# A change to a kernel

A Trainium2 kernel in Tile. Each change is traced through the code before it is run; then its result is given, and at the end why.

## The inputs

From the reference program:

~~~python
D_MODEL = 2048
BATCH = 1
SEQ = 256
DEPTH = 1
HEAD_DIM = 128
DIL_GROUPS = ((128, 1), (512, 4), (2048, 16))
HEADS_PER_DIL_GROUP = 4
N_HEADS_A = HEADS_PER_DIL_GROUP * len(DIL_GROUPS)
N_HEADS_B = 4
WIDTH_A = N_HEADS_A * HEAD_DIM
WIDTH_B = N_HEADS_B * HEAD_DIM
A_OUT = HEADS_PER_DIL_GROUP * HEAD_DIM
D_IN = 3 * WIDTH_A + 3 * WIDTH_B + 2 * D_MODEL
D_FF = 5632
CONV_WIDTH = 3
PLE_DIM = 256
BLOCK = 128
RMS_EPS = 1e-6
ALIBI_MAX = 8.0
N_Q_HEADS = 16
N_KV_HEADS = 2
HEAD_DIM_2 = 64
Q_PER_KV = N_Q_HEADS // N_KV_HEADS
WINDOW = 128
ATTN_WIDTH = N_Q_HEADS * HEAD_DIM_2
KV_WIDTH = N_KV_HEADS * HEAD_DIM_2
SSM_GROUP = 16
SSM_GROUPS = 32
SSM_WIDTH = SSM_GROUP * SSM_GROUPS
SSM_STATE = 64
DT_MIN = 0.001
DT_MAX = 0.1
IN_COLS = ATTN_WIDTH + 2 * KV_WIDTH + SSM_WIDTH + 2 * D_MODEL
NEG_BIG = -1e30
_drawn_inputs = setup_inputs
def setup_inputs(seed=0):
    out = dict(first_inputs(seed))
    for name, value in second_inputs(seed + 1).items():
        if name != "x":
            out[name + "_2"] = value
    return out
def setup_inputs(seed=0):
    import zlib
    import numpy as np
    out = dict(_drawn_inputs(seed))
    spreads = {}
    factors = {'conv_b': 6.741,
     'attn_norm_g_2': 8.0,
     'b_in_2': 8.0,
     'attn_sinks_2': 8.0,
     'ssm_a_re_2': 64.0,
     'ssm_a_im_2': 64.0,
     'ssm_log_dt_2': 64.0,
     'ssm_b_re_2': 64.0,
     'ssm_b_im_2': 64.0,
     'ssm_c_re_2': 64.0,
     'ssm_c_im_2': 64.0,
     'b_glu_2': 8.0,
     'ffn_norm_g_2': 5.733,
     'conv_b_2': 8.0,
     'final_norm_g_2': 7.775}
    for name, (base, spread) in spreads.items():
        noise = np.random.default_rng([zlib.crc32(name.encode()), seed]).standard_normal(out[name].shape)
        drawn = base * np.exp(spread * noise) if base else spread * noise
        out[name] = __import__('jax').numpy.asarray(drawn.astype(out[name].dtype))
    for name, factor in factors.items():
        out[name] = (out[name] * factor).astype(out[name].dtype)
    return out
~~~

## The kernel

This version passes the check below. Parts that the changes do not touch are left out, as marked.

~~~python
import math
from collections import deque
from contextlib import ExitStack
import numpy as np
import concourse.bass as bass
import concourse.tile as tile
from concourse import mybir
F32 = mybir.dt.float32
F32R = mybir.dt.float32r
BF16 = mybir.dt.bfloat16
I32 = mybir.dt.int32
AF = mybir.ActivationFunctionType
OP = mybir.AluOpType
AX = mybir.AxisListType
PSUM = bass.MemoryType.PSUM
D = 2048
DFF = 5632
EPS = 1e-6
BIG = 3e32
NB = DFF // 512
RAW_BUFS = 4
HL_BUFS = 4
LEAD = 3
T4_BUFS = 25
SLOW_BUDGET = 1.7
DEBT = 4.0
WARM = (4, 2, 3)
FIRST_SIZES = [1, 1, 2, 2, 2]
X_PIECES = {0: [0], 2: [1], 3: [2], 4: [3], 5: [4, 5], 6: [6, 7]}
BG_AT_ONCE = 2
def shape_constants():
    i = np.arange(128)
    d = (i[:, None] - i[None, :]).astype(np.float64)
    blocks = []
    for dil in (1, 4, 16):
        diag = np.where((d >= 0) & (d % dil == 0), d, BIG)
        off = d + 128
        off = np.where((off % dil == 0) & ((off <= 128) if dil == 1 else True), off, BIG)
        blocks += [off, diag]
    tri = (i[:, None] >= i[None, :]).astype(np.float64)
    ones = np.ones((128, 128))
    before = np.where(i[:, None] < i[None, :], 0.0, -1e30)
    neg = np.concatenate([before, np.zeros((128, 128)), before], 1)
    diag2 = np.where(d >= 0, d, BIG)
    off2 = np.where(d < 0, d + 128, BIG)
    par = np.zeros((128, 128))
    par[:, 0] = (i // 16) % 2 == 0
    par[:, 1] = (i // 16) % 2 == 1
    return np.concatenate(blocks + [tri, ones, neg, off2, diag2, np.eye(128), par], 1).astype(np.float32)
C_DIST, C_TRI, C_ONES, C_NEG, C_D2, C_ID, C_PAR = 0, 768, 896, 1024, 1408, 1664, 1792
SLOPES_1 = np.exp2(-8.0 * np.arange(1, 13, dtype=np.float32) / np.float32(12)).astype(np.float32)
SLOPES_2 = np.exp2(-8.0 * np.arange(1, 17, dtype=np.float32) / np.float32(16)).astype(np.float32)
def operand(x):
    return x[:, 0], x[:, 1], x
class Unit:
    def __init__(self, chunks, n, evac, pre=None, turned=False, mid=None, tail=0):
        self.mid, self.tail, self.kept = mid, tail, []
        self.chunks, self.n, self.evac, self.pre, self.turned = chunks, n, evac, pre, turned
        self.kh = 1024 // n if turned else 2
        self.banks = n // 128 if turned else 2
    def matmuls(self, nc, ps, ops, hi, lo, first, end, left):
        nk, n = len(ops), self.n
        if left < self.tail:
            self.kept.append((ops, hi, lo, first, end))
            for t in range(2 if end else 0):
                for x in self.kept:
                    self.products(nc, ps, *x, [(k, t) for k in range(len(x[0]))])
                if t == 0:
                    self.mid(ps)
            return
        order = [(k, t) for k in range(nk) for t in range(self.banks)]
        if end:
            order.sort(key=lambda kt: kt[1])
        half = len(order) // 2
        self.products(nc, ps, ops, hi, lo, first, end, order[:half])
        if self.mid and end:
            self.mid(ps)
        self.products(nc, ps, ops, hi, lo, first, end, order[half:])
    def products(self, nc, ps, ops, hi, lo, first, end, order):
        nk, n = len(ops), self.n
        for k, t in order:
            xh, xl, both = ops[k]
            s = slice(t * 128, t * 128 + 128)
            start, stop = first and k == 0, end and k == nk - 1
            if self.turned:
                nc.tensor.matmul(ps[t], hi[:, k, s], both, start=start, stop=False)
                nc.tensor.matmul(ps[t][:, 0:256], lo[:, k, s], xh, start=False, stop=stop)
            else:
                o = ps[t][:, :n]
                nc.tensor.matmul(o, xl[:, s], hi[:, k, :n], start=start, stop=False)
                nc.tensor.matmul(o, xh[:, s], hi[:, k, :n], start=False, stop=False)
                nc.tensor.matmul(o, xh[:, s], lo[:, k, :n], start=False, stop=stop)
class Prog:
    def __init__(self, tc, ctx, ins, out, tap=None):
        self.tc, self.nc, self.ins, self.out = tc, tc.nc, ins, out
        self.tap = tap or (lambda *a: None)
        pool = lambda name, bufs=1, **k: ctx.enter_context(tc.tile_pool(name=name, bufs=bufs, **k))
        self.p_raw = pool("raw", RAW_BUFS)
        self.p_hl = pool("hl", HL_BUFS)
        self.p_t4 = pool("t4", T4_BUFS)
        self.p_b16 = pool("b16", 2)
        self.p_row = pool("row", 2)
        self.p_sm = pool("sm", 4)
        self.p_c = pool("const", 1)
        self.p_acc = pool("acc", 4, space=PSUM)
        self.p_tp = pool("tp", 2, space=PSUM)
        self.p_ms = pool("ms", 2, space=PSUM)
        self.items = []
        self.fg = deque()
        self.bg = deque()
        self.slow = deque()
        self.born = {}
        self.hs = 0
        self.budget = SLOW_BUDGET
        self.XT = {}
        self.n = 0
        self.pre_dma = {}
    def name(self, s):
        self.n += 1
        return f"{s}_{self.n}"
    def t4(self, shape, dt=F32, name="t"):
        return self.p_t4.tile(shape, dt, name=self.name(name), tag="t4")
    def b16(self, shape, name="b"):
        return self.p_b16.tile(shape, F32, name=self.name(name), tag="b16")
    def sm(self, shape, name="s", dt=F32, bufs=4):
        return self.p_sm.tile(shape, dt, name=self.name(name), tag=f"sm{name}", bufs=bufs)
    def const(self, shape, name, dt=F32):
        return self.p_c.tile(shape, dt, name=name)
    def tp(self, shape):
        return self.p_tp.tile(shape, F32, name=self.name("tp"), tag="tp")
    def ms(self, shape):
        return self.p_ms.tile(shape, F32, name=self.name("ms"), tag="ms")
    def advance(self, q):
        while q:
            try:
                next(q[0])
                return
            except StopIteration:
                q.popleft()
    def job(self, gen):
        self.fg.append(gen)
        self.born[gen] = self.hs
    def charge(self, cost):
        self.budget -= cost
    def stage(self, q, job):
        try:
            self.charge(next(job) or 0)
        except StopIteration:
            q.remove(job)
    def step(self, moved):
        for _ in range(2 if len(self.fg) > 2 else 1):
# ... lines 152 to 165 left out
    def need(self, key):
        while key not in self.XT:
            if self.fg:
                self.advance(self.fg)
            else:
                assert self.bg or self.slow, f"nothing makes {key}"
                self.advance(self.bg or self.slow)
        return self.XT[key]
    def ahead(self, keys):
        moved = False
        for k in keys[self.hs:self.hs + 2]:
            if any(x not in self.XT for x in k):
                self.advance(self.fg)
                moved = True
        return moved
    def wait(self, *keys):
        while any(k not in self.XT for k in keys):
            yield
    def drain(self, q):
        while q:
            self.advance(q)
    def unit(self, w, k0, nk, n0, n, xt, evac, pre=None, sizes=None, turned=False, mid=None, tail=0):
        chunks, c = [], 0
        sizes = list(sizes or [])
        while c < nk:
            m = sizes.pop(0) if sizes else min(2048 // n if turned else 4, nk - c)
            chunks.append((w, k0 + c * 128, m, n0, n, [(xt, c + a) if isinstance(xt, str) else xt[c + a] for a in range(m)]))
            c += m
        self.items.append(Unit(chunks, n, evac, pre, turned, mid, tail))
    def call(self, fn):
        self.items.append(fn)
    def run(self, setup):
# ... lines 198 to 204 left out
        def dma(upto):
            while st["dma"] < min(upto, len(chunks)):
                i = st["dma"]
                w, k0, m, n0, n, _ = chunks[i][2]
                if i in self.pre_dma:
                    self.pre_dma[i]()
                kc = 2 * chunks[i][0].kh
                shape = [128, kc, 2048 // kc]
                raw = self.p_raw.tile(shape, F32, name=f"raw{i}", tag="raw")
                nc.sync.dma_start(raw[:, :m, :n], w[k0:k0 + m * 128, n0:n0 + n].rearrange("(k p) n -> p k n", p=128))
                raws[i] = raw
                st["dma"] += 1
        def split(upto):
            while st["half"] < min(upto, len(halves)):
# ... lines 219 to 223 left out
                hi = self.p_hl.tile([128, kh, 1024 // kh], F32R, name=f"hi{s}", tag="hi")
                lo = self.p_hl.tile([128, kh, 1024 // kh], F32R, name=f"lo{s}", tag="lo")
# ... lines 226 to 233 left out
        for u in self.items:
# ... lines 235 to 240 left out
            for i, c in enumerate(u.chunks):
                _, _, m, _, n, xt = c
                for h in range(0, m, u.kh):
                    ops = [self.need(x) for x in xt[h:h + u.kh]]
                    split(self.hs + 1)
                    if ps is None:
                        ps = [self.p_acc.tile([128, 512], F32, name=self.name("acc"), tag="acc")
# ... lines 248 to 262 left out
    def transpose(self, out, in_):
        n = in_.shape[0]
        self.nc.tensor.transpose(out, in_, self.ident[:n, :n])
    def cols(self, specs, ahead=2, wait=3):
        nc = self.nc
        pend = deque()
        for spec in list(specs) + [None] * ahead:
            if spec is not None:
                rows, dst = spec
                r = self.p_row.tile([128, 128], F32, name=self.name("rows"), tag="rows", bufs=3)
# ... lines 273 to 284 left out
    def row_bcast(self, vec):
        r = self.p_row.tile([128, 512], F32, name=self.name("gb"), tag="gb")
        n = vec.shape[-1]
        self.nc.gpsimd.dma_start(r[:, :n], bass.AP(tensor=vec.tensor, offset=vec.offset, ap=[[0, 128], [1, n]]))
        return r
    def split_to(self, dst, src):
        hi, lo = dst
        self.nc.scalar.activation(hi, src, AF.Copy)
        self.nc.vector.tensor_tensor(lo, src, hi.bitcast(F32), op=OP.subtract)
    def xt_job(self, name, kt0, X, gain=None, nk=4):
        nc = self.nc
        for a0 in range(0, nk, 2):
            m = min(2, nk - a0)
            ps = self.tp([128, 2, 256])
            for a in range(m):
                for t in range(2):
                    self.transpose(ps[:, a, t * 128:(t + 1) * 128], X[:, t, (a0 + a) * 128:(a0 + a + 1) * 128])
            xt = self.t4([128, 2, 2, 256], F32R, name)
            if gain is None:
                self.split_to((xt[:, :m, 0], xt[:, :m, 1]), ps[:, :m])
            else:
                for a in range(m):
                    k = kt0 + a0 + a
                    nc.scalar.activation(xt[:, a, 0], ps[:, a], AF.Copy, scale=gain[:, k:k + 1])
                for a in range(m):
                    k = kt0 + a0 + a
                    nc.vector.scalar_tensor_tensor(xt[:, a, 1], ps[:, a], gain[:, k:k + 1], xt[:, a, 0].bitcast(F32),
                                                   op0=OP.mult, op1=OP.subtract)
            for a in range(m):
                self.XT[name, kt0 + a0 + a] = operand(xt[:, a])
            yield
    def rstd_begin(self, ss):
        v = self.sm([128, 2], "v")
        self.nc.vector.tensor_reduce(v, ss[:, :, 0:3], axis=AX.X, op=OP.add)
        self.nc.vector.tensor_scalar(v, v, 0.5 / D, 0.5 * EPS, op0=OP.mult, op1=OP.add)
        return v
    def rstd(self, ss, v, name, urgent=True, cols=(0, 1)):
        nc = self.nc
        e = nc.vector if urgent else nc.gpsimd
        if len(cols) == 1:
            ss, v = ss[:, cols[0]:cols[0] + 1], v[:, cols[0]:cols[0] + 1]
        n = len(cols)
        nc.vector.scalar_tensor_tensor(v, ss[:, :, 3], 0.5 / D, v, op0=OP.mult, op1=OP.add)
        y = self.sm([128, n], "y", I32)
        e.tensor_scalar(y, v.bitcast(I32), -0.5, float(0x5F3759DF - (1 << 22) - (1 << 31)), op0=OP.mult, op1=OP.add)
        y = y.bitcast(F32)
        out = self.const([128, n], name)
        for it in range(3):
            t = self.sm([128, n], "nt")
            y2 = out if it == 2 else self.sm([128, n], "ny")
            if urgent:
                for c in [slice(c, c + 1) for c in range(n)]:
                    e.scalar_tensor_tensor(t[:, c], y[:, c], v[:, c], y[:, c], op0=OP.mult, op1=OP.mult)
                for c in [slice(c, c + 1) for c in range(n)]:
                    e.scalar_tensor_tensor(y2[:, c], t[:, c], -1.5, y[:, c], op0=OP.add, op1=OP.mult)
            else:
                e.tensor_tensor(t, y, y, op=OP.mult)
                e.tensor_tensor(t, t, v, op=OP.mult)
                e.tensor_scalar(t, t, -1.5, None, op0=OP.add)
                e.tensor_tensor(y2, t, y, op=OP.mult)
            y = y2
        return out
    def square(self, ss, t, j, x):
        junk = self.p_row.tile([128, 512], BF16, name=self.name("junk"), tag="junk", bufs=1)
        self.nc.scalar.activation(junk[:, :x.shape[-1]], x, AF.Square, accum_out=ss[:, t, j:j + 1])
    def rows(self, r):
        p = self.tp([128, 2, 128])
        for t in range(2):
            self.transpose(p[:, t], r[:, t:t + 1].to_broadcast([128, 128]))
        o = self.p_row.tile([128, 2, 128], F32, name=self.name("R"), tag="gb")
        self.nc.scalar.activation(o, p, AF.Copy)
        return o.rearrange("p t n -> p (t n)")[:, None, :].to_broadcast([128, 2, 256])
    def sum_parts(self, o, ps):
        for a in range(2):
            self.nc.scalar.activation(o[:, a], ps[a][:, 256:512], AF.Copy)
        for a in range(2):
            self.nc.vector.tensor_tensor(o[:, a], o[:, a], ps[a][:, 0:256], op=OP.add)
    def evac_scaled(self, ps, rstd, name):
        o = self.t4([128, 2, 512], name=name)
        for t in range(2):
            self.nc.scalar.activation(o[:, t, :], ps[t], AF.Copy, scale=rstd[:, t:t + 1])
        return o
def first_block(P):
    nc, I = P.nc, P.ins
    w_in = I["w_in"][0]
    S = {}
    C = I["shape_consts"]
    tok = lambda ap: ap.rearrange("(t p) n -> p t n", p=128)
    def setup():
        warm = P.t4([128, 2, 512], BF16, name="warm")
        nc.vector.memset(warm, 0.0)
        nc.scalar.preload_act_table_set("natural_log_exp_and_others")
        P.ident = P.const([128, 128], "ident")
        nc.sync.dma_start(P.ident, C[:, C_ID:C_ID + 128])
        def warm_up(n):
            p = P.ms([128, 512])
            for _ in range(n):
                nc.tensor.matmul(p, warm[:, 0, :128], warm[:, 1], start=True, stop=True)
        warm_up(WARM[0])
        S["x"] = P.b16([128, 2, D], "x")
        S["ss0"] = P.const([128, 2, 4], "ss0")
        P.g_mix = P.const([128, 16], "g_mix")
        r = P.p_row.tile([128, 128], F32, name=P.name("rows"), tag="rows", bufs=3)
        nc.sync.dma_start(r[:16], I["g_mix_pre"].rearrange("o (r c) -> (o r) c", c=128))
        p = P.tp([128, 16])
        P.transpose(p, r[:16])
        nc.vector.tensor_copy(P.g_mix, p)
        P.job(x_job())
        warm_up(WARM[1])
        def before_first():
            P.advance(P.fg)
            warm_up(WARM[2])
        P.items.insert(0, before_first)
    def load_x(dst, n0, n):
        nc.sync.dma_start(dst[:, :, n0:n0 + n], tok(I["x"][0])[:, :, n0:n0 + n])
    def x_piece(i):
        for j in X_PIECES[i]:
            load_x(S["x"], 256 * j, 256)
    P.pre_dma = {i: (lambda i=i: x_piece(i)) for i in X_PIECES}
    def x_job():
        for j in range(4):
            xj = S["x"][:, :, j * 512:(j + 1) * 512]
            yield from P.xt_job("u", 4 * j, xj, P.g_mix)
        for j in range(4):
            for t in range(2):
                P.square(S["ss0"], t, j, S["x"][:, t, j * 512:(j + 1) * 512])
            yield
        r = P.XT["rstd"] = P.rstd(S["ss0"], P.rstd_begin(S["ss0"]), "rstd0", urgent=False)
        P.XT["rstdq"] = P.const([128, 2], "rstdq")
        nc.vector.tensor_scalar(P.XT["rstdq"], r, 1.0 / math.sqrt(128.0), None, op0=OP.mult)
        yield
        S["cB"] = P.t4([128, 640], name="cB")
        nc.sync.dma_start(S["cB"], C[:, C_TRI:C_TRI + 640])
        S["cA"] = P.t4([128, 768], name="cA")
        nc.sync.dma_start(S["cA"], C[:, C_DIST:C_DIST + 768])
        P.slow.append(columns())
        yield
    def columns():
        rows = lambda ap: ap.rearrange("o (r c) -> (o r) c", c=128)
        P.g_ffn = P.const([128, 16], "g_ffn")
        P.cw1 = P.const([128, 4, 88], "cw1")
        cw = I["conv_w"][0].rearrange("w (r c) -> w r c", c=128)
        specs = [(rows(I["g_ffn_pre"]), P.g_ffn)] + [(cw[w], P.cw1[:, w]) for w in range(3)]
        specs.append((rows(I["conv_b"]), P.cw1[:, 3]))
        yield from P.cols(specs + second_columns(P))
        nc.vector.tensor_scalar(P.bq, P.bq, 0.125, None, op0=OP.mult)
    def alloc_heads(key, how):
        def go():
            S[key] = how()
        return go
    def rows(q):
        if ("R", q) not in S:
            S["R", q] = P.rows(P.need("rstdq" if q else "rstd"))
        return S["R", q]
    def qk(key, n0, q, sizes=None):
        def evac(ps, i):
            o = S[key][:, 2 * i:2 * i + 2]
            P.sum_parts(o, ps)
            def job():
                nc.vector.tensor_tensor(o, o, rows(q), op=OP.mult)
                if i:
                    P.XT[key] = True
                yield
            P.job(job())
        def both(ps):
            for i in range(2):
                evac(ps[2 * i:2 * i + 2], i)
        if sizes:
            P.unit(w_in, 0, 16, n0, 512, "u", both, sizes=sizes, turned=True)
        else:
            for i in range(2):
                P.unit(w_in, 0, 16, n0 + 256 * i, 256, "u", lambda ps, i=i: evac(ps, i), turned=True)
    def vv(key, n0):
        def evac(ps):
            for t in range(2):
                nc.scalar.activation(S[key][:, t], ps[t], AF.Copy, scale=P.need("rstd")[:, t:t + 1])
            P.XT[key] = True
        P.unit(w_in, 0, 16, n0, 512, "u", evac)
    def heads4(name):
        return P.t4([128, 4, 256], name=name)
    def stick(h):
        yield from P.wait("qb", "kb")
        q, k, cB = S["qb"], S["kb"], S["cB"]
        tri, ones, neg = cB[:, 0:128], cB[:, 128:256], cB[:, 256:640]
# ... lines 469 to 471 left out
        z = P.ms([128, 384])
        nc.tensor.matmul(z[:, 0:256], k[:, h, 0:128], q[:, h, :], start=True, stop=True)
        nc.tensor.matmul(z[:, 256:384], k[:, h, 128:256], q[:, h, 128:256], start=True, stop=True)
        buf = P.t4([128, 2, 384], name="stick")
# ... lines 476 to 491 left out
        yield
        yield from P.wait("vb")
        v = S["vb"]
        o = P.ms([128, 256])
# ... lines 496 to 502 left out
    def start_stick():
        P.bg.extend(stick(h) for h in range(4))
    def dilated(s, qt):
        yield from P.wait(*[f"{c}a{g}" for g in range(3) for c in "qkv"])
        nk = 1 + qt
        n = 3 * nk * 128
# ... lines 509 to 550 left out
    P.setup = setup
    for key, n0 in (("qb", 4608), ("kb", 5120)):
        P.call(alloc_heads(key, lambda key=key: heads4(key)))
# ... lines 554 to 558 left out
    def alloc_A():
        big = [P.b16([128, 4, 1024], "qkv") for _ in range(2)]
        for i, key in enumerate(A_keys):
            buf = big[i // 4][:, i % 4] if i < 8 else P.t4([128, 1024], name=key)
            S[key] = buf.rearrange("p (h t) -> p h t", h=2 if key[0] == "v" else 4)
# ... lines 564 to 566 left out
        n0 = {"q": 0, "k": 1536, "v": 3072}[key[0]] + 512 * g
# ... lines 568 to 570 left out
    def gate_unit(c, j):
        def evac(ps):
            gates[c, j] = P.evac_scaled(ps, P.need("rstd"), "g" + c)
        P.unit(w_in, 0, 16, 6144 + (2048 if c == "b" else 0) + 512 * j, 512, "u", evac)
    def branch(c, j):
        def pre():
            g = gates[c, j]
            nc.scalar.activation(g, g, AF.Sigmoid)
        def evac(ps):
            g = gates[c, j]
            for t in range(2):
                nc.vector.tensor_tensor(g[:, t], g[:, t], ps[t], op=OP.mult)
            if c == "b":
                ga = gates.pop(("a", j))
                nc.vector.tensor_tensor(ga, ga, g, op=OP.add)
                gates.pop(("b", j))
                P.job(P.xt_job("mix", 4 * j, ga))
# ... lines 588 to 598 left out
    def start_out():
        S["ss1"] = P.const([128, 2, 4], "ss1")
        S["ss2"] = P.const([128, 2, 4], "ss2")
        P.h = P.b16([128, 2, D], "h")
        for j in range(4):
            load_x(P.h, 512 * j, 512)
        pe = P.t4([128, 2, 256], name="p")
        nc.gpsimd.dma_start(pe, tok(I["p"][0, 0]))
        P.job(P.xt_job("p", 0, pe, nk=2))
    def out_unit(j):
        def pre():
            S["gb", j] = P.row_bcast(I["g_mix_post"][0, 512 * j:512 * (j + 1)])
# ... lines 611 to 626 left out
        P.unit(I["w_out"][0], 0, 16, 512 * j, 512, "mix", evac, pre)
    def normed(name, rstd, fs, gb, gain):
        def add(i):
            if i < 8:
                f, c = fs(i // 2), slice(256 * (i % 2), 256 * (i % 2) + 256)
                for t in range(2):
                    if i >= 6:
                        nc.vector.tensor_tensor(f[:, t, c], f[:, t, c], gb[:, c], op=OP.mult)
                    hi = P.h[:, t, 256 * i:256 * i + 256]
                    nc.vector.scalar_tensor_tensor(hi, f[:, t, c], rstd[:, t:t + 1], hi, op0=OP.mult, op1=OP.add)
        add(0)
        add(1)
        yield
        yield
        for j in range(4):
            for i, _ in enumerate(P.xt_job(name, 4 * j, P.h[:, :, j * 512:(j + 1) * 512], gain)):
                add(2 * j + i + 2)
                if i == 1 and gain is not None:
                    for t in range(2):
                        P.square(S["ss2"], t, j, P.h[:, t, j * 512:(j + 1) * 512])
                yield
    def norm_job(gb):
        yield from normed("h", S["rstd1"], lambda j: fgs[j], gb, P.g_ffn)
        fgs.clear()
        P.XT["rstd_f"] = P.rstd(S["ss2"], P.rstd_begin(S["ss2"]), "rstd2", urgent=False)
        yield
    P.e = {}
    def e_unit(j):
        def evac(ps):
            P.e[j] = P.t4([128, 2, 512], name="e")
            for t in range(2):
                nc.scalar.activation(P.e[j][:, t], ps[t], AF.Copy)
            P.charge(9)
        P.unit(I["w_ple_in"][0], 0, 2, 512 * j, 512, "p", evac, mid=(lambda ps: P.advance(P.fg)) if j % 2 else None)
# ... lines 661 to 665 left out
    def start_ffn():
        S["f"] = P.b16([128, 2, D], "f")
    def down(ps, j, first, last):
        f = S["f"][:, :, j * 512:(j + 1) * 512]
        for t in range(2):
            if first:
                nc.scalar.activation(f[:, t], ps[t], AF.Copy)
            else:
# ... lines 674 to 676 left out
        if last:
            gb = S.pop(("gb", j))
            if j == 2:
                S["v3"] = P.rstd_begin(S["ss3"])
            if j == 3:
                S["rstd3"] = P.rstd(S["ss3"], S["v3"], "rstd3")
# ... lines 683 to 688 left out
    P.call(lambda: S.__setitem__("ss3", P.const([128, 2, 4], "ss3")))
    ffn(P, I["w_up"][0], I["w_down"][0], "h", lambda: P.need("rstd_f"), lambda: P.cw1, AF.Gelu_apprx_tanh, True, down,
        lambda j: S.__setitem__(("gb", j), P.row_bcast(I["g_ffn_post"][0, 512 * j:512 * (j + 1)])),
        lambda: P.slow.append(P.ssm_params()))
    for j in range(2, 4):
        e_unit(j)
    P.ss_x2 = None
    def ple_unit(j):
        def evac(ps):
            if P.ss_x2 is None:
                P.ss_x2 = P.const([128, 2, 4], "ss4")
            g = P.t4([128, 2, 512], name="ple")
            hj = P.h[:, :, j * 512:(j + 1) * 512]
            e = P.e.pop(j)
            for t in range(2):
                nc.scalar.activation(g[:, t], ps[t], AF.Sigmoid)
                nc.vector.tensor_tensor(g[:, t], g[:, t], e[:, t], op=OP.mult)
                nc.vector.tensor_tensor(hj[:, t], hj[:, t], g[:, t], op=OP.add)
            def job():
                yield from P.xt_job("x2", 4 * j, hj, P.g_attn)
                for t in range(2):
                    P.square(P.ss_x2, t, j, hj[:, t])
                if j == 3:
                    P.XT["rstd_x2"] = P.rstd(P.ss_x2, P.rstd_begin(P.ss_x2), "rstd4", urgent=False)
                yield
            P.job(job())
        P.unit(I["w_ple_gate"][0], 0, 16, 512 * j, 512, "h2", evac)
    for j in range(4):
        ple_unit(j)
def ffn(P, w_up, w_down, xt, rstd, cw, gelu, conv_value, down, last_pre, before_last=None, last_how={}):
    nc = P.nc
    R = {}
    def rows():
        if not R:
            R[0] = P.rows(rstd())
        return R[0]
    def conv(src, dst, f):
        c = cw()
        for a in range(2):
            nc.scalar.activation(dst[:, a], src[:, a], AF.Identity, scale=c[:, 2, f + a:f + a + 1],
                                 bias=c[:, 3, f + a:f + a + 1])
        for a in range(2):
            for w, sh in ((1, 1), (0, 2)):
                nc.vector.scalar_tensor_tensor(dst[:, a, sh:], src[:, a, :256 - sh], c[:, w, f + a:f + a + 1],
                                               dst[:, a, sh:], op0=OP.mult, op1=OP.add)
    def features(ps):
        o = P.t4([128, 2, 2, 256], name="up")
        P.sum_parts(o[:, 0], ps)
        return o
    G = {}
    def gate_evac(b):
        def evac(ps):
            o = features(ps)
            def job():
                src, dst = o[:, 0], o[:, 1]
                nc.vector.tensor_tensor(src, src, rows(), op=OP.mult)
                conv(src, dst, 2 * b)
                yield
                nc.scalar.activation(dst, dst, gelu)
                G[b] = dst
            P.job(job())
        return evac
    def value_evac(b):
        def evac(ps):
            o = features(ps)
            def job():
                g = G.pop(b)
                v = o[:, 0]
                nc.vector.tensor_tensor(v, v, rows(), op=OP.mult)
                if conv_value:
                    conv(v, o[:, 1], 44 + 2 * b)
                    v = o[:, 1]
                    yield
                nc.vector.tensor_tensor(g, g, v, op=OP.mult)
                t = P.t4([128, 2, 2, 256], F32R, "gt")
                P.split_to((t[:, :, 0], t[:, :, 1]), g)
                for a in range(2):
                    P.XT[xt + "g", 2 * b + a] = operand(t[:, a])
                yield
            P.job(job())
        return evac
    def ups(b):
        cols = (0, DFF) if conv_value else (DFF, 0)
        if b == 0:
            P.unit(w_up, 0, 16, cols[0], 512, xt, lambda ps: [gate_evac(i)(ps[2 * i:2 * i + 2]) for i in range(2)], turned=True)
        for i in (2 * b, 2 * b + 1):
            if b:
                P.unit(w_up, 0, 16, cols[0] + 256 * i, 256, xt, gate_evac(i), turned=True)
            P.unit(w_up, 0, 16, cols[1] + 256 * i, 256, xt, value_evac(i), turned=True)
    def downs(b0, b1):
        for j in range(4):
            P.unit(w_down, b0 * 512, 4 * (b1 - b0), 512 * j, 512,
                   [(xt + "g", 4 * b0 + k) for k in range(4 * (b1 - b0))],
                   lambda ps, j=j: down(ps, j, b0 == 0, b1 == NB),
                   (lambda j=j: last_pre(j)) if b1 == NB else None,
                   **(last_how if b1 == NB and j == 3 else {}))
# ... lines 785 to 799 left out
    nc, I = P.nc, P.ins
    rows = lambda ap: ap.rearrange("o (r c) -> (o r) c", c=128)
    P.g_attn = P.const([128, 16], "g_attn")
    P.g_ffn2 = P.const([128, 16], "g_ffn2")
    P.cw2 = P.const([128, 4, 44], "cw2")
    P.bq = P.const([128, 8], "bq")
    P.bu = P.const([128, 4], "bu")
    P.bk = P.const([128, 2], "bk")
    P.dskip = P.const([128, 4], "dskip")
# ... lines 809 to 812 left out
    P.sinks = P.const([128, 16], "sinks")
    P.bv = P.const([128, 128], "bv")
    for dst, src in ((P.sinks, I["attn_sinks_2"][0]), (P.bv, b[0, 1152:1280])):
        nc.gpsimd.dma_start(dst, bass.AP(tensor=src.tensor, offset=src.offset, ap=[[0, 128], [1, src.shape[0]]]))
# ... lines 817 to 820 left out
def second_block(P):
    nc, I = P.nc, P.ins
    w_in, b_in = I["w_in_2"][0], I["b_in_2"][0]
    S = {}
    C = I["shape_consts"]
    rstd = lambda: P.need("rstd_x2")
    def ssm_params():
        w = P.t4([128, 64, 16], name="ssmw")
        n_used = [0]
        def col():
            n_used[0] += 1
            return w[:, n_used[0] - 1]
# ... lines 833 to 840 left out
        L = P.t4([128, 1024], name="Lbc")
# ... lines 842 to 848 left out
        r = P.p_row.tile([128, 128], F32, name=P.name("rows"), tag="rows", bufs=3)
# ... lines 850 to 876 left out
        PW = S["PW"] = tab[:, 0:512].rearrange("p (r i j) -> p r i j", r=2, i=16)
        AR = S["AR"] = tab[:, 512:832].rearrange("p (c l h r i) -> p c l h r i", c=2, l=5, h=2, r=2)
# ... lines 879 to 898 left out
        BP = P.t4([128, 2, 16, 32], name="BP")
# ... lines 900 to 911 left out
        BT = S["BT"] = P.t4([128, 2, 4, 128], name="BT")
# ... lines 913 to 918 left out
        CP = P.t4([128, 2, 4, 2, 64], name="CP")
# ... lines 920 to 922 left out
        CT = S["CT"] = P.t4([128, 2, 4, 128], name="CT")
# ... lines 924 to 931 left out
        def cmul(o, a, b, tmp):
            (orr, oi), (xr, xi), (yr, yi) = o, a, b
            tt(tmp[0], xr, yr, OP.mult)
            tt(tmp[1], xi, yi, OP.mult)
            tt(tmp[2], xr, yi, OP.mult)
            tt(tmp[3], xi, yr, OP.mult)
            tt(orr, tmp[0], tmp[1], OP.subtract)
            tt(oi, tmp[2], tmp[3], OP.add)
# ... lines 940 to 959 left out
    P.ssm_params = ssm_params
    def ssm():
        yield from P.wait("ssm", "uT")
        uT, BT, CT, PW, AR = S["uT"], S["BT"], S["CT"], S["PW"], S["AR"]
        tt = lambda o, a, b, op: nc.vector.tensor_tensor(o, a, b, op=op)
        X = P.b16([128, 2, 8, 16, 16], "xs")
        def inputs(hf, i0):
            ps = [P.tp([128, 2, 256]) for _ in range(2)]
            for ri in range(2):
                for a in range(2):
                    kt, sub = 2 * hf + (i0 + a) // 4, (i0 + a) % 4
                    rows = slice(32 * sub, 32 * sub + 32)
                    nc.tensor.matmul(ps[a][:, ri], BT[rows, ri, kt], uT[rows, kt], start=True, stop=True)
            for a in range(2):
                nc.scalar.activation(X[:, :, i0 + a].rearrange("p r j b -> p r (j b)"), ps[a], AF.Copy)
        def outputs(hf, q):
            kt = 2 * hf + q
            p = P.tp([128, 256])
            for sub in range(4):
                o = p[32 * sub:32 * sub + 32]
                for ri in range(2):
                    nc.tensor.matmul(o, CT[:, ri, kt, 32 * sub:32 * sub + 32],
                                     X[:, ri, 4 * q + sub].rearrange("p j b -> p (j b)"), start=ri == 0, stop=ri == 1)
            nc.vector.scalar_tensor_tensor(uT[:, kt], uT[:, kt], P.dskip[:, kt:kt + 1], p, op0=OP.mult, op1=OP.add)
        def level(hf, lev, src, dst):
            n = src.shape[-1]
            A = [AR[:, c, lev, hf, :, :, None].to_broadcast([128, 2, 8, n]) for c in range(2)]
            v = [z[:, :16 * n].rearrange("p (r i b) -> p r i b", r=2, i=8) for z in (m, m2)]
            tt(v[0], A[0], src, OP.mult)
            tt(v[1], A[1], src, OP.mult)
            yield 0.5
            tt(dst, dst, v[0], OP.add)
            for ri in range(2):
                tt(dst[:, ri], dst[:, ri], v[1][:, 1 - ri], OP.add)
            yield 0.6
        def across(hf, i0):
            sh = [128, 4, 15, 15]
            v = [z[:, :900].rearrange("p (i j b) -> p i j b", i=4, j=15) for z in (m, m2)]
            c = [X[:, ri, i0:i0 + 4, 15:16, 0:15].to_broadcast(sh) for ri in range(2)]
            a = [PW[:, ri, 8 * hf + i0:8 * hf + i0 + 4, 0:15, None].to_broadcast(sh) for ri in range(2)]
            x = [X[:, ri, i0:i0 + 4, 0:15, 1:16] for ri in range(2)]
            for ro, ra, rc, op in ((0, 0, 0, OP.add), (0, 1, 1, OP.subtract), (1, 0, 1, OP.add), (1, 1, 0, OP.add)):
                z = v[ra]
                tt(z, a[ra], c[rc], OP.mult)
                yield 1.0
                tt(x[ro], x[ro], z, op)
                yield 1.0
# ... lines 1007 to 1042 left out
        yield
    def features(ps, key, dst, scale, bias, by_step=False):
        tk = P.evac_scaled(ps, rstd(), "tk")
        def job():
            for a0 in (0, 2):
                pt = P.tp([128, 2, 256])
                for a in range(2):
                    for t in range(2):
                        P.transpose(pt[:, a, t * 128:(t + 1) * 128], tk[:, t, (a0 + a) * 128:(a0 + a + 1) * 128])
                for a in range(2):
                    k = a0 + a
                    o, i = dst()[:, k], pt[:, a]
                    if by_step:
                        o, i = o.rearrange("p (j b) -> p b j", j=16), i.rearrange("p (b j) -> p b j", b=16)
                    nc.scalar.activation(o, i, AF.Identity, scale=scale, bias=bias(k))
                yield
            P.XT[key] = True
        P.job(job())
    def proj(n0, n, evac, pre=None):
        P.unit(w_in, 0, 16, n0, n, "x2", evac, pre)
    def alloc(key, shape):
        def go():
            S[key] = P.t4(shape, name=key)
        P.call(go)
# ... lines 1067 to 1077 left out
        def job():
            pt = P.tp([128, 2, 256])
            for g in range(2):
                for t in range(2):
                    P.transpose(pt[:, g, t * 128:(t + 1) * 128], tk[:, t, g].rearrange("p d e -> p (d e)"))
            for g in range(2):
                nc.scalar.activation(S["kd"][:, g], pt[:, g], AF.Identity, bias=P.bk[:, g:g + 1])
            P.XT["kd"] = True
            yield
        P.job(job())
    def alloc_kv():
        t = P.t4([128, 1024], name="kv")
        S["v"] = t[:, 256:512]
        S["kd"] = t[:, 512:1024].rearrange("p (a n) -> p a n", a=2)
        S["d2"] = t[:, 0:256]
        nc.gpsimd.dma_start(S["d2"], C[:, C_D2:C_D2 + 256])
    P.call(alloc_kv)
    proj(1024, 256, kv_evac)
    def window(g, hq, qt):
        yield from P.wait("kd", f"q{g}")
        nk = 1 + qt
        w = nk * 128
# ... lines 1100 to 1164 left out
        P.call(lambda g=g: P.bg.extend(window(g, hq, qt) for hq in range(2) for qt in range(2)))
    gates = {}
    def gate_unit(c, j):
        n0 = {"a": 1792, "s": 3840}[c] + 512 * j
        def pre():
            S["gb", c, j] = P.row_bcast(b_in[n0:n0 + 512])
        def evac(ps):
            gb = S.pop(("gb", c, j))
            o = gates[c, j] = P.t4([128, 2, 512], name="g" + c)
            for t in range(2):
                nc.vector.scalar_tensor_tensor(o[:, t], ps[t], rstd()[:, t:t + 1], gb, op0=OP.mult, op1=OP.add)
            P.charge(1.3)
        proj(n0, 512, evac, pre)
    def branch(c, j):
        def pre():
            g = gates[c, j]
            nc.scalar.activation(g, g, AF.Sigmoid)
        def evac(ps):
            g = gates[c, j]
            for t in range(2):
                nc.vector.tensor_tensor(g[:, t], g[:, t], ps[t], op=OP.mult)
            if c == "s":
                ga = gates.pop(("a", j))
                nc.vector.tensor_tensor(ga, ga, g, op=OP.add)
                gates.pop((c, j))
                P.job(P.xt_job("mg", 4 * j, ga))
        w, nk, xt = {"a": (I["w_branch_attn_2"][0], 8, "at"), "s": (I["w_branch_ssm_2"][0], 4, "sg")}[c]
        P.unit(w, 0, nk, 512 * j, 512, xt, evac, pre)
    def glu_unit(i):
        def evac(ps):
            gb = S["bglu"][:, 512 * i:512 * i + 512]
            o = P.t4([128, 2, 512], name="glu")
            for t in range(2):
                nc.vector.tensor_tensor(o[:, t], ps[t], gb, op=OP.add)
            if i == 0:
                S["glu"] = o
            else:
                nc.scalar.activation(o, o, AF.Sigmoid)
                nc.vector.tensor_tensor(S["glu"], S["glu"], o, op=OP.mult)
                P.job(P.xt_job("sg", 0, S.pop("glu")))
        P.unit(I["w_glu_2"][0], 0, 4, 512 * i, 512, "ys", evac)
    def load_bglu():
        S["bglu"] = P.t4([128, 1024], name="bglu")
        v = I["b_glu_2"][0]
        nc.gpsimd.dma_start(S["bglu"], bass.AP(tensor=v.tensor, offset=v.offset, ap=[[0, 128], [1, 1024]]))
    for c in "as":
        for j in range(4):
# ... lines 1212 to 1218 left out
    for j in range(4):
        branch("s", j)
    S["ss"] = None
    def out_unit(j):
        def evac(ps):
            if S["ss"] is None:
                S["ss"] = P.const([128, 2, 4], "ss5")
            hj = P.h[:, :, j * 512:(j + 1) * 512]
            for t in range(2):
                nc.vector.tensor_tensor(hj[:, t], hj[:, t], ps[t], op=OP.add)
            def job():
                yield from P.xt_job("hx", 4 * j, hj, P.g_ffn2)
                for t in range(2):
                    P.square(S["ss"], t, j, hj[:, t])
                if j == 3:
                    P.XT["rstd_hx"] = P.rstd(S["ss"], P.rstd_begin(S["ss"]), "rstd5", urgent=False)
                yield
            P.job(job())
        P.unit(I["w_out_2"][0], 0, 16, 512 * j, 512, "mg", evac)
    for j in range(4):
        out_unit(j)
    def down(ps, j, first, last):
        hj = P.h[:, :, j * 512:(j + 1) * 512]
        if first and j == 0:
            S["ss6"] = P.const([128, 2, 4], "ss6")
        if last and j == 3:
            final(ps, 1)
            return
        for t in range(2):
            nc.vector.tensor_tensor(hj[:, t], hj[:, t], ps[t], op=OP.add)
            if last:
                P.square(S["ss6"], t, j, hj[:, t])
        if last:
            gb = S.pop(("gb", "final", j))
            if j == 2:
                S["v6"] = P.rstd_begin(S["ss6"])
            for t in range(2):
                nc.vector.tensor_tensor(hj[:, t], hj[:, t], gb, op=OP.mult)
    def final(ps, t):
        h = P.h[:, t]
        nc.vector.tensor_tensor(h[:, 1536:], h[:, 1536:], ps[t], op=OP.add)
        P.square(S["ss6"], t, 3, h[:, 1536:])
        r = P.rstd(S["ss6"], S["v6"], f"rstd6{t}", cols=(t,))
        for j in (0, 1, 3, 2):
            hj = h[:, j * 512:(j + 1) * 512]
# ... lines 1264 to 1273 left out
def two_pi_parts():
    rest, parts = 2 * math.pi, []
    for bits in (11, 11, 11):
        e = math.floor(math.log2(rest))
        q = 2.0 ** (e - bits + 1)
        p = math.floor(rest / q) * q
        parts.append(p)
        rest -= p
    return parts + [float(np.float32(rest))]
_INS = ['x', 'p', 'g_mix_pre', 'w_in', 'w_branch_a', 'w_branch_b', 'w_out', 'g_mix_post', 'g_ffn_pre', 'w_up',
# ... lines 1284 to 1287 left out
def body(tc, ins, out):
    with ExitStack() as ctx:
        P = Prog(tc, ctx, ins, out)
        ctx.enter_context(tc.manual_schedule())
        first_block(P)
        second_block(P)
        P.run(P.setup)
def kernel(**inputs):
# ... lines 1296 to 1301 left out
    for name, a in data.items():
        arrays[f"in_{name}_dram"] = a
        ins[name] = nc.dram_tensor(f"in_{name}_dram", a.shape, mybir.dt.from_np(a.dtype), kind="ExternalInput").ap()
    out = nc.dram_tensor("out_0_dram", (1, 256, D), F32, kind="ExternalOutput").ap()
# ... lines 1306 to 1310 left out
~~~

## The check

Each version is built for the chip and then run in the instruction-level simulator with its race detector on. The run must end, and the outputs must be finite and agree with the reference within bounds. A version can fail by a data race, a semaphore race, a deadlock, NaN or inf, wrong values, a read of memory that it has not written, or a refusal by the build. The simulator fills memory that was never written with NaN and refuses most reads of bytes that still belong to an earlier tile. Tile gives a tile its slot at its first write; tiles of one tag take their slots in the order in which the code first writes them, while other ready work may be reordered; a deadlock over slots is found when the kernel is built. The race detector takes semaphore waits and drains, with what follows from them, as order. Queue order serves between TensorE's matmuls and transposes, except in the row-tile case below; on another engine it does not order a compute instruction's write after an earlier compute instruction's read, whatever the distance. It also counts as data races, when nothing orders them, two engines on one PSUM bank and 32-partition quadrant, reads included; two matmuls from different row tiles of one tiling mode into one bank and quadrant; and two Pool instructions in which different Q7 cores both read or both write the same 16 partitions, the cores being counted from each operand's start partition. A wait on an engine's compute instruction covers its earlier compute instructions. Most reads of SBUF or PSUM bytes last written under another tensor's name are refused, padding included.

## Change 1, to the kernel above

~~~diff
--- before.py
+++ after.py
@@ -25,8 +25,8 @@
 SLOW_BUDGET = 1.7
 DEBT = 4.0
 WARM = (4, 2, 3)
-FIRST_SIZES = [1, 1, 2, 2, 2]
-X_PIECES = {0: [0], 2: [1], 3: [2], 4: [3], 5: [4, 5], 6: [6, 7]}
+FIRST_SIZES = [1, 1, 2, 2, 2, 2, 2, 2, 2]
+X_PIECES = {3: [2], 4: [3], 5: [4], 6: [5], 7: [6], 8: [7]}
 BG_AT_ONCE = 2
 def shape_constants():
     i = np.arange(128)
@@ -71,25 +71,29 @@
         order = [(k, t) for k in range(nk) for t in range(self.banks)]
         if end:
             order.sort(key=lambda kt: kt[1])
-        half = len(order) // 2
+        half = 0 if self.turned else len(order) // 2
         self.products(nc, ps, ops, hi, lo, first, end, order[:half])
         if self.mid and end:
             self.mid(ps)
         self.products(nc, ps, ops, hi, lo, first, end, order[half:])
     def products(self, nc, ps, ops, hi, lo, first, end, order):
         nk, n = len(ops), self.n
+        if self.turned:
+            for k, t in order:
+                s = slice(t * 128, t * 128 + 128)
+                nc.tensor.matmul(ps[t], hi[:, k, s], ops[k][2], start=first and k == 0, stop=False)
+            for k, t in order:
+                s = slice(t * 128, t * 128 + 128)
+                nc.tensor.matmul(ps[t][:, 0:256], lo[:, k, s], ops[k][0], start=False, stop=end and k == nk - 1)
+            return
         for k, t in order:
-            xh, xl, both = ops[k]
+            xh, xl, _ = ops[k]
             s = slice(t * 128, t * 128 + 128)
             start, stop = first and k == 0, end and k == nk - 1
-            if self.turned:
-                nc.tensor.matmul(ps[t], hi[:, k, s], both, start=start, stop=False)
-                nc.tensor.matmul(ps[t][:, 0:256], lo[:, k, s], xh, start=False, stop=stop)
-            else:
-                o = ps[t][:, :n]
-                nc.tensor.matmul(o, xl[:, s], hi[:, k, :n], start=start, stop=False)
-                nc.tensor.matmul(o, xh[:, s], hi[:, k, :n], start=False, stop=False)
-                nc.tensor.matmul(o, xh[:, s], lo[:, k, :n], start=False, stop=stop)
+            o = ps[t][:, :n]
+            nc.tensor.matmul(o, xl[:, s], hi[:, k, :n], start=start, stop=False)
+            nc.tensor.matmul(o, xh[:, s], hi[:, k, :n], start=False, stop=False)
+            nc.tensor.matmul(o, xh[:, s], lo[:, k, :n], start=False, stop=stop)
 class Prog:
     def __init__(self, tc, ctx, ins, out, tap=None):
         self.tc, self.nc, self.ins, self.out = tc, tc.nc, ins, out
@@ -318,31 +322,20 @@
         self.nc.vector.tensor_reduce(v, ss[:, :, 0:3], axis=AX.X, op=OP.add)
         self.nc.vector.tensor_scalar(v, v, 0.5 / D, 0.5 * EPS, op0=OP.mult, op1=OP.add)
         return v
-    def rstd(self, ss, v, name, urgent=True, cols=(0, 1)):
+    def rstd(self, ss, v, name, cols=(0, 1)):
         nc = self.nc
-        e = nc.vector if urgent else nc.gpsimd
         if len(cols) == 1:
             ss, v = ss[:, cols[0]:cols[0] + 1], v[:, cols[0]:cols[0] + 1]
         n = len(cols)
         nc.vector.scalar_tensor_tensor(v, ss[:, :, 3], 0.5 / D, v, op0=OP.mult, op1=OP.add)
-        y = self.sm([128, n], "y", I32)
-        e.tensor_scalar(y, v.bitcast(I32), -0.5, float(0x5F3759DF - (1 << 22) - (1 << 31)), op0=OP.mult, op1=OP.add)
-        y = y.bitcast(F32)
+        y = self.sm([128, n], "y")
+        nc.vector.tensor_scalar(y, v, 2.0, 1.0, op0=OP.mult, op1=OP.add)
+        t = self.sm([128, n], "nt")
         out = self.const([128, n], name)
-        for it in range(3):
-            t = self.sm([128, n], "nt")
-            y2 = out if it == 2 else self.sm([128, n], "ny")
-            if urgent:
-                for c in [slice(c, c + 1) for c in range(n)]:
-                    e.scalar_tensor_tensor(t[:, c], y[:, c], v[:, c], y[:, c], op0=OP.mult, op1=OP.mult)
-                for c in [slice(c, c + 1) for c in range(n)]:
-                    e.scalar_tensor_tensor(y2[:, c], t[:, c], -1.5, y[:, c], op0=OP.add, op1=OP.mult)
-            else:
-                e.tensor_tensor(t, y, y, op=OP.mult)
-                e.tensor_tensor(t, t, v, op=OP.mult)
-                e.tensor_scalar(t, t, -1.5, None, op0=OP.add)
-                e.tensor_tensor(y2, t, y, op=OP.mult)
-            y = y2
+        for c in [slice(c, c + 1) for c in range(n)]:
+            nc.vector.scalar_tensor_tensor(t[:, c], y[:, c], v[:, c], y[:, c], op0=OP.mult, op1=OP.mult)
+        nc.vector.tensor_scalar(t, t, -1.0, 1.5, op0=OP.mult, op1=OP.add)
+        nc.vector.tensor_tensor(out, t, y, op=OP.mult)
         return out
     def square(self, ss, t, j, x):
         junk = self.p_row.tile([128, 512], BF16, name=self.name("junk"), tag="junk", bufs=1)
@@ -373,19 +366,21 @@
     def setup():
         warm = P.t4([128, 2, 512], BF16, name="warm")
         nc.vector.memset(warm, 0.0)
-        nc.scalar.preload_act_table_set("natural_log_exp_and_others")
         P.ident = P.const([128, 128], "ident")
         nc.sync.dma_start(P.ident, C[:, C_ID:C_ID + 128])
+        S["x"] = P.b16([128, 2, D], "x")
+        load_x(S["x"], 0, 256, nc.scalar)
+        r = P.p_row.tile([128, 128], F32, name=P.name("rows"), tag="rows", bufs=3)
+        nc.scalar.dma_start(r[:16], I["g_mix_pre"].rearrange("o (r c) -> (o r) c", c=128))
+        load_x(S["x"], 256, 256, nc.scalar)
+        nc.scalar.preload_act_table_set("natural_log_exp_and_others")
         def warm_up(n):
             p = P.ms([128, 512])
             for _ in range(n):
                 nc.tensor.matmul(p, warm[:, 0, :128], warm[:, 1], start=True, stop=True)
         warm_up(WARM[0])
-        S["x"] = P.b16([128, 2, D], "x")
         S["ss0"] = P.const([128, 2, 4], "ss0")
         P.g_mix = P.const([128, 16], "g_mix")
-        r = P.p_row.tile([128, 128], F32, name=P.name("rows"), tag="rows", bufs=3)
-        nc.sync.dma_start(r[:16], I["g_mix_pre"].rearrange("o (r c) -> (o r) c", c=128))
         p = P.tp([128, 16])
         P.transpose(p, r[:16])
         nc.vector.tensor_copy(P.g_mix, p)
@@ -395,8 +390,8 @@
             P.advance(P.fg)
             warm_up(WARM[2])
         P.items.insert(0, before_first)
-    def load_x(dst, n0, n):
-        nc.sync.dma_start(dst[:, :, n0:n0 + n], tok(I["x"][0])[:, :, n0:n0 + n])
+    def load_x(dst, n0, n, e=nc.sync):
+        e.dma_start(dst[:, :, n0:n0 + n], tok(I["x"][0])[:, :, n0:n0 + n])
     def x_piece(i):
         for j in X_PIECES[i]:
             load_x(S["x"], 256 * j, 256)
@@ -404,12 +399,19 @@
     def x_job():
         for j in range(4):
             xj = S["x"][:, :, j * 512:(j + 1) * 512]
-            yield from P.xt_job("u", 4 * j, xj, P.g_mix)
+            if j == 0:
+                for a in range(2):
+                    for _ in P.xt_job("u", a, xj[:, :, a * 128:(a + 1) * 128], P.g_mix, nk=1):
+                        pass
+                yield
+                yield from P.xt_job("u", 2, xj[:, :, 256:512], P.g_mix, nk=2)
+            else:
+                yield from P.xt_job("u", 4 * j, xj, P.g_mix)
         for j in range(4):
             for t in range(2):
                 P.square(S["ss0"], t, j, S["x"][:, t, j * 512:(j + 1) * 512])
             yield
-        r = P.XT["rstd"] = P.rstd(S["ss0"], P.rstd_begin(S["ss0"]), "rstd0", urgent=False)
+        r = P.XT["rstd"] = P.rstd(S["ss0"], P.rstd_begin(S["ss0"]), "rstd0")
         P.XT["rstdq"] = P.const([128, 2], "rstdq")
         nc.vector.tensor_scalar(P.XT["rstdq"], r, 1.0 / math.sqrt(128.0), None, op0=OP.mult)
         yield
@@ -648,7 +650,7 @@
     def norm_job(gb):
         yield from normed("h", S["rstd1"], lambda j: fgs[j], gb, P.g_ffn)
         fgs.clear()
-        P.XT["rstd_f"] = P.rstd(S["ss2"], P.rstd_begin(S["ss2"]), "rstd2", urgent=False)
+        P.XT["rstd_f"] = P.rstd(S["ss2"], P.rstd_begin(S["ss2"]), "rstd2")
         yield
     P.e = {}
     def e_unit(j):
@@ -709,7 +711,7 @@
                 for t in range(2):
                     P.square(P.ss_x2, t, j, hj[:, t])
                 if j == 3:
-                    P.XT["rstd_x2"] = P.rstd(P.ss_x2, P.rstd_begin(P.ss_x2), "rstd4", urgent=False)
+                    P.XT["rstd_x2"] = P.rstd(P.ss_x2, P.rstd_begin(P.ss_x2), "rstd4")
                 yield
             P.job(job())
         P.unit(I["w_ple_gate"][0], 0, 16, 512 * j, 512, "h2", evac)
@@ -1231,7 +1233,7 @@
                 for t in range(2):
                     P.square(S["ss"], t, j, hj[:, t])
                 if j == 3:
-                    P.XT["rstd_hx"] = P.rstd(S["ss"], P.rstd_begin(S["ss"]), "rstd5", urgent=False)
+                    P.XT["rstd_hx"] = P.rstd(S["ss"], P.rstd_begin(S["ss"]), "rstd5")
                 yield
             P.job(job())
         P.unit(I["w_out_2"][0], 0, 16, 512 * j, 512, "mg", evac)
~~~

### Trace

1. Hunks in order.
   - `FIRST_SIZES` grows to nine chunks; `X_PIECES` drops pieces 0 and 1 and moves later ones.
   - `matmuls` and `products` reorder the turned products in the acc banks.
   - `rstd` gets a new start value and one step instead of three (tags `smy`, `smnt`; the `smny` tiles go).
   - `setup` issues x pieces 0 and 1 and the gain rows on the ACT queue, and preloads the table afterwards.
   - `load_x` takes an engine.
   - `x_job` splits k-tiles 0 and 1 into two t4 tiles.
   - Four callers lose `urgent=False`.

2. Chunks. The sizes 1+1+2·7 = 16 match `nk = 16`. For n = 512, turned, `kh = 1024 // 512 = 2`, so each chunk is one half: nine halves. The old list gave 1,1,2,2,2,4,4, which is also nine halves. Raw has shape [128, 4, 512] and m ≤ 2 fits.

3. x pieces. Piece j holds k-tiles 2j and 2j+1.
   - Chunk 3 covers k 4-5 and brings piece 2; chunk 5 covers k 8-9 and brings piece 4; chunk 8 covers k 14-15 and brings piece 7.
   - Pieces 0 and 1 are written in `setup` by `load_x(S["x"], 0, 256, nc.scalar)` and the call at 256, before `P.job(x_job())`.
   - Could the job read a piece before its load is written? `ahead` looks two halves on, while raw has four slots. The exact pace sits in `run` and `step`, partly left out. The printed lines show no read ahead of its load.

4. Turned products. For the first half, k = 0, `start=first and k == 0` goes to each bank t = 0..3 with all 512 columns, before any `lo` product there. The `lo` products then add into columns 0:256 with `start=False`. Each `ps[t]` is its own bank, so no start clears another group. The last half stops on k = nk-1. The sum is the same set of products. The Trainium skill says matmuls start and complete in program order. With `half = 0` only a turned unit changes, and no printed turned unit passes `mid`. This closes.

5. Queues in `setup`. The ACT queue may issue plain DMAs by the skill's DMA page. `r[:16]` is written in full, [16, 128], before `P.transpose(p, r[:16])` reads it, and Tile supplies the wait. `load_x` is defined before `setup` runs, since `P.setup = setup` is called only from `run`. `S["x"]` is allocated before its first load.

6. `x_job`, j = 0. For a = 0 and 1, `xt_job("u", a, ..., nk=1)` has m = 1, so keys ("u", 0) and ("u", 1) are made with gain columns 0 and 1. Only `xt[:, 0]` is written and every read stays inside it, so no unwritten half is read. Then `xt_job("u", 2, xj[:, :, 256:512], nk=2)` makes keys 2 and 3. The u operands now take nine t4 slots instead of eight out of 25. Does that close a slot cycle? The total needs left-out lines, so no failure can be shown.

7. `rstd`, operands. `y`, `t`, `v` and `out` are all [128, n] fp32 in SBUF on VectorE. Every column of `t` is written by the loop before the two full-width reads. The removed Pool operations take nothing that others wait on, as Tile orders the new ones. Legality closes.

8. `rstd`, arithmetic. With m = mean square + eps, `rstd_begin` and the third-operand addition give v = m/2. The old start was the bit trick with its sign set; each step `(t - 1.5) * y` flips the sign, so three steps end positive and near 1/sqrt(m). The new start is `y = v * 2.0 + 1.0` = 1 + m. One step follows: t = y²·m/2, out = y·(1.5 − t).
   - m = 0.5: y = 1.5, t = 0.5625, out = 1.406 against 1.414. This is good only by coincidence.
   - m = 1: y = 2, t = 2, out = −1 against +1.
   - m = 2: y = 3, t = 9, out = −22.5 against 0.707.
   - m = 10: y = 11, t = 605, out ≈ −6638 against 0.316.
   - m near 0: out ≈ 1.5 whatever m is.

   For large m, out ≈ −m⁴/2, so the step diverges instead of converging.

9. Is every norm on this path? `rstd0` (x), `rstd2`, `rstd3`, `rstd4`, `rstd5` and `rstd6` are all printed calls of this function. Seven different tensors cannot all have mean square near 0.5 in each token row. So the results are wrong on every schedule.

10. Do they stay finite? The size of x is not printed, so this is an estimate with x of unit variance.
   - `rstd0` ≈ −1. The mix output is added into `P.h`, giving m of perhaps 1.25: y = 2.25, t ≈ 3.16, `rstd2` ≈ −3.7, so the normalised row has rms about 4.
   - The FFN multiplies gelu(gate) by value, so f may have m of a few tens. For m = 20, y = 21, t = 4410, `rstd3` ≈ −9.3e4, and `normed`-style addition leaves h at rms about 4e5, m about 1.7e11.
   - `rstd4` then needs y² ≈ 3e22, t ≈ 2.5e33 and out ≈ −4e44, past the fp32 maximum: inf. Its product with any zero, or a difference of two infs, is NaN.

11. A milder path. Suppose f is small and h reaches `rstd4` at m = 2.5: out ≈ −48, rows of rms about 76. The second block adds its output directly into `P.h`, which can reach m of some hundreds. `rstd5` at m = 300 is about −4e9, giving rows of 7e10. The second FFN multiplies two such features, near 1e21, and `down` adds them to `hj` with no post-norm. `P.square(S["ss6"], ...)` squares that to about 1e42, which is inf. Only residual rows staying near or below m = 1 throughout would keep all finite.

12. Weighing. The queue moves, chunk sizes, split tiles and product order close on the printed lines, apart from the slot count of step 6 and the pace of step 3, which are only possible faults. The `rstd` start value fails on every schedule: at least wrong values. Its fourth-power growth, compounded over seven norms and an un-normed product, most likely overflows fp32 before the output. The forecast is inf or NaN, with finite wrong values as the alternative if the rows stay small.

Verdict before the run: it produces NaN or inf (chance of passing: 2 in 100).

### Result

The version produced NaN or inf.

~~~text
NonfiniteError: dt.float32@h_247_4215_set:[[4096, 128], [1, 512]]_acted has 27995 nonfinite elements, 42.71697998046875%
~~~

## Trying a fix

Steps 8 and 10 already found this fault. The 27995 nonfinite elements, 42.7% of a 128 by 512 access, are reported at an activation on tile h, to which the badly scaled rows are added. `rstd` needs a start near 1/sqrt(2v) and enough steps, still on VectorE.

~~~diff
--- before.py
+++ after.py
@@ -329,12 +329,14 @@
         n = len(cols)
         nc.vector.scalar_tensor_tensor(v, ss[:, :, 3], 0.5 / D, v, op0=OP.mult, op1=OP.add)
-        y = self.sm([128, n], "y")
-        nc.vector.tensor_scalar(y, v, 2.0, 1.0, op0=OP.mult, op1=OP.add)
+        y = self.sm([128, n], "y", I32)
+        nc.vector.tensor_scalar(y, v.bitcast(I32), -0.5, float(0x5F3759DF - (1 << 22)), op0=OP.mult, op1=OP.add)
+        y = y.bitcast(F32)
         t = self.sm([128, n], "nt")
         out = self.const([128, n], name)
-        for c in [slice(c, c + 1) for c in range(n)]:
-            nc.vector.scalar_tensor_tensor(t[:, c], y[:, c], v[:, c], y[:, c], op0=OP.mult, op1=OP.mult)
-        nc.vector.tensor_scalar(t, t, -1.0, 1.5, op0=OP.mult, op1=OP.add)
-        nc.vector.tensor_tensor(out, t, y, op=OP.mult)
+        for it in range(3):
+            for c in [slice(c, c + 1) for c in range(n)]:
+                nc.vector.scalar_tensor_tensor(t[:, c], y[:, c], v[:, c], y[:, c], op0=OP.mult, op1=OP.mult)
+            nc.vector.tensor_scalar(t, t, -1.0, 1.5, op0=OP.mult, op1=OP.add)
+            nc.vector.tensor_tensor(out if it == 2 else y, t, y, op=OP.mult)
         return out
     def square(self, ss, t, j, x):
~~~

The start has exponent and mantissa near 1/sqrt(2v), and three steps square its small error down to fp32 rounding. The step `1.5 - t` keeps the sign, so the start is positive and the `1 << 31` term is not wanted. Rewriting `y` and `t` in place adds no slot, and Tile orders the writes. The remaining risk is a second fault hidden by the first, such as the loading pace of step 3; it looks small. Chance of passing: 88 in 100.

The patched version passed the check.

The pass confirms that a near start and three steps on VectorE keep the outputs within bounds; the patched version was not run on a chip. It cures the fault and adds no ordering beyond what the data need. It gives up the linear start and the single step, and keeps the other hunks. All printed norms share `rstd`, so no second place needs mending.

## Why change 1 failed

The rule is arithmetic in the code: one Newton step for 1/sqrt(m) lands near the root only from a start near it, and from a start above sqrt(3/m) it turns negative, as at m = 1, 2 and 10 in step 8. Before the change, the `0x5F3759DF` bit pattern gave such a start for any ordinary positive m, with its sign set, and three sign-flipping steps ended positive. A chip would be harmed too: the same fp32 arithmetic gives wrong scales and growth there (not run).

The trace in hindsight. Step 8 decided it, with step 9 spreading the fault over the norms. The values of step 8 recount. Step 9 lists six names and then says "Seven different tensors"; the call for `rstd1` stands in left-out lines. Steps 10 and 11 are estimates: the variance of x and m = 20 or 300 were assumed, and they put the first inf in `rstd4` or in the square for `ss6`. The result settles that nonfinite values arise, but neither route. The doubts of steps 3 and 6, load pace and the ninth t4 slot, were no fault: the patched version keeps that chunking and those tiles, and passed.

To carry over. When a Newton reciprocal square root gets a new starting value or fewer steps, evaluate it by hand at several mean squares such as 0.5, 1, 2 and 10, and follow the error through the later norms, since one step from a poor start can land further from the root.
